# A change to a kernel

A Trainium2 kernel in raw Bass. Each change is traced through the code before it is run; then its result is given, and at the end why.

## The inputs

From the reference program:

~~~python
D_MODEL = 1024
BATCH = 1
SEQ = 256
DEPTH = 1
MIX_WIDTH = D_MODEL
ATT_HEADS = 8
ATT_HEAD_DIM = 64
ATT_W = ATT_HEADS * ATT_HEAD_DIM
ROPE_DIM = ATT_HEAD_DIM // 4
ROPE_THETA = 500000.0
MOBA_BLOCK = 256
MOBA_TOPK = 3
Q_BLOCK = 64
MLSTM_HEADS = 4
MLSTM_QK_DIM = 64
MLSTM_V_DIM = 128
ML_QK_W = MLSTM_HEADS * MLSTM_QK_DIM
ML_V_W = MLSTM_HEADS * MLSTM_V_DIM
MLSTM_CHUNK = 64
D_FF = 4 * D_MODEL
EPS = 1e-6
IN_SPLITS = (ATT_W, ATT_W, ATT_W, ML_QK_W, ML_QK_W, ML_V_W, ML_V_W, MLSTM_HEADS, MLSTM_HEADS)
IN_WIDTH = 3 * ATT_W + 2 * ML_QK_W + 2 * ML_V_W + 2 * MLSTM_HEADS
DEPTH_2 = 2
ATTN_HEADS = 4
HEAD_DIM = 64
ATTN_W = ATTN_HEADS * 2 * HEAD_DIM
ROT_DIM = HEAD_DIM // 4
Q_BLOCK_2 = 128
CONV_W = 512
CONV_K = 31
D_FF_2 = ((int(math.ceil(8 * D_MODEL / 3)) + 255) // 256) * 256
N_BRANCH = 2
Q_OFF = 0
K_OFF = Q_OFF + ATTN_W
V_OFF = K_OFF + ATTN_W
C_OFF = V_OFF + ATTN_W
G_OFF = C_OFF + 2 * CONV_W
N_IN = G_OFF + N_BRANCH * D_MODEL
N_MOD = 6
def setup_inputs(seed=0):
    out = dict(first_inputs(seed))
    for name, value in second_inputs(seed + 1).items():
        if name != "x":
            out[name + "_2"] = value
    return out
def setup_inputs(seed=0):
    import zlib
    import numpy as np
    out = dict(_drawn_inputs(seed))
    spreads = {}
    factors = {'b_igate': 28.357,
     'g_mlstm_out': 3.505,
     'g_mix_post': 3.405,
     'g_mlp_pre': 4.018,
     'g_mlp_post': 4.231,
     'ada_b_2': 3.423,
     'norm1_g_2': 8.0,
     'lambda_q1_2': 6.925,
     'lambda_k1_2': 5.012,
     'subln_g_2': 38.71,
     'dw_conv_b_2': 25.402,
     'conv_ln_g_2': 45.947,
     'conv_ln_b_2': 43.769,
     'norm2_g_2': 8.0,
     'final_g_2': 32.152,
     'lambda_q2_2': 2.698}
    for name, (base, spread) in spreads.items():
        noise = np.random.default_rng([zlib.crc32(name.encode()), seed]).standard_normal(out[name].shape)
        drawn = base * np.exp(spread * noise) if base else spread * noise
        out[name] = __import__('jax').numpy.asarray(drawn.astype(out[name].dtype))
    for name, factor in factors.items():
        out[name] = (out[name] * factor).astype(out[name].dtype)
    return out
~~~

## The kernel

This version passes the check below. Parts that the changes do not touch are left out, as marked.

~~~python
from contextlib import ExitStack
import numpy as np
import concourse.bass as bass
from concourse import mybir
F32 = mybir.dt.float32
F32R = mybir.dt.float32r
I32 = mybir.dt.int32
ALU = mybir.AluOpType
ACT = mybir.ActivationFunctionType
AX = mybir.AxisListType
P = 128
S = 256
TT = S // P
D = 1024
KD = D // P
GF = 512
GT = GF // P
CK = 4
RING = 3
LEAD = 2
EPS = 1e-6
EPS_SUB = 1e-5
QK = 64
SCALE = QK ** -0.5
ATTN_HEADS = 4
FAR = 3e38
TAPS_BEFORE, ROPE_AT, TAPS_AFTER = (13, 13, 9, 12, 7, 12), ("", "", "q", "", "k", ""), (0, 0, 2, 0, 2, 0)
TAPS_PER_UNIT = 9
CONV_END = 5
UNITS = 8
TAPS = 31
MH = 4
LAYERS = 2
MODS = 48
ADA_GROUPS = MODS // GT
ADA_K = 2
ADA_RING = 4
ADA_P = KD // ADA_K
LAMBDA_INIT = [0.8 - 0.6 * float(np.exp(-0.3 * l)) for l in range(LAYERS)]
MAGIC = 1.5 * 2.0 ** 23
TWO_PI = (6.28125, 0.0019350051879882812, 3.0199157663446332e-07)
PI = float(np.float32(np.pi))
BEFORE_PI = 3.1415925
C_ID, C_ROT, C_ONE = 0, P, 2 * P
C_ADD, C_MUL, C_FREQ = 3 * P, 6 * P, 9 * P
C_ALL = 9 * P + 1
# ... lines 47 to 50 left out
    half = QK // 8
# ... lines 52 to 70 left out
    def __init__(self):
        self.n = {}
    def __call__(self, name, by=1):
        self.n[name] = self.n.get(name, 0) + by
        return self.n[name]
    def seen(self, name):
        return self.n.get(name, 0)
class Own:
    def __init__(self, eng, sem, steps):
        self.eng, self.sem, self.steps, self.n, self.last = eng, sem, steps, Tally(), None
    def __call__(self, ins, name=None, value=None):
        name = name or self.steps
        ins.then_inc(self.sem(name), 1)
        self.last = name, value or self.n(name)
        return self.last[1]
    def settle(self):
        self.eng.wait_ge(self.sem(self.last[0]), self.last[1])
def plan(t):
    chunks, groups = [], {}
# ... lines 90 to 125 left out
def two_blocks(nc, t, consts, out):
    chunks, groups = plan(t)
    NCH = len(chunks)
# ... lines 129 to 158 left out
    NROW = 0
# ... lines 160 to 162 left out
    NMOD = LAYERS * MODS
# ... lines 164 to 167 left out
    with ExitStack() as ctx:
        def sb(name, shape, dt=F32, on=ctx):
            return on.enter_context(nc.sbuf_tensor(name, shape, dt))
        def ps(name, shape):
            return ctx.enter_context(nc.psum_tensor(name, shape, F32))
        sems = {}
        def sem(name):
            if name not in sems:
                sems[name] = nc.alloc_semaphore(name)
            return sems[name]
        mm = ps("mm", [P, 4, GF])
        pa = ps("pa", [P, GF])
# ... lines 180 to 183 left out
        ada_raw = sb("ada_raw", [P, ADA_RING, ADA_K, GF])
# ... lines 185 to 190 left out
        sq = sb("sq", [P, KD, S])
        rstd = sb("rstd", [P, 2, S])
# ... lines 193 to 199 left out
        small = sb("small", [P, 24])
        nlam = sb("nlam", [P, LAYERS])
        mixA = ExitStack()
        qk1 = sb("qk1", [P, KD, S], on=mixA)
        v1 = sb("v1", [P, TT, GF], on=mixA)
        early = ExitStack()
        xin = sb("xin", [P, TT, D], on=early)
        early.close()
        mqk = sb("mqk", [P, 4, S], on=mixA)
        mv = sb("mv", [P, TT, GF], on=mixA)
        mo = sb("mo", [P, 4, S], on=mixA)
        wg = sb("wg", [P, KD, 8], on=mixA)
        att = ExitStack()
        att_hi = sb("att_hi", [P, 4, S], F32R, on=att)
        att_lo = sb("att_lo", [P, 4, S], F32R, on=att)
        att.close()
        hng = sb("hng", [P, KD, S], on=mixA)
        gbias = sb("gbias", [4, 2], on=mixA)
        gate = sb("gate", [4, 8, S], on=mixA)
        acol = sb("acol", [P, TT, 4], on=mixA)
        start = ExitStack()
        rows = sb("rows", [P, P], on=start)
        adab = sb("adab", [P, P], on=start)
        cwr = sb("cwr", [P, LAYERS, GF], on=start)
        posi = sb("posi", [1, 2 * S], I32, on=start)
        posf = sb("posf", [1, 2 * S], on=start)
        start.close()
        sA = sb("sA", [P, 2, 3 * P], on=mixA)
        pA = sb("pA", [P, 2, 3 * P], on=mixA)
# ... lines 229 to 247 left out
        sB = sb("sB", [P, 2, 3 * P], on=mixB)
        pB = sb("pB", [P, 2, 3 * P], on=mixB)
        ptB = sb("ptB", [P, 3 * P], on=mixB)
        oB = sb("oB", [P, S], on=mixB)
        mixB.close()
        last = ExitStack()
        outf = sb("outf", [P, KD, S], on=last)
        outt = sb("outt", [P, TT, D], on=last)
        last.close()
        u_hi = sb("u_hi", [P, 32, S], F32R)
        u_lo = sb("u_lo", [P, 32, S], F32R)
        ident = cst[:, C_ID:C_ID + P]
        rot = cst[:, C_ROT:C_ROT + P]
        ones = cst[:, C_ONE:C_ONE + P]
        def pcols(name):
            at, _, tiles = pack[name]
            return parT[:, at:at + tiles]
        def banks(name):
            g = groups[name][0]
            return mm[:, 2 * (g % 2):2 * (g % 2) + 2, :]
        def tile_of(src, f):
            return src[:, f // 2, (f % 2) * S:(f % 2) * S + S]
        def freed(name):
            g = groups[name][0]
            return f"group_free{g % 2}", g // 2 + 1
# ... lines 273 to 275 left out
        def todoB(l):
            return [((l, "in", g), j) for g in (5, 6, 7, 8) for j in range(2)]
        def out_chunks(l):
            return sorted(groups[(l, "out", 0)][1] + groups[(l, "out", 1)][1])
        block = ctx.enter_context(nc.Block())
        @block.sync
        def _(sp):
            sp.dma_start(cst[:, C_ID:C_ID + P], consts[:, C_ID:C_ID + P]).then_inc(sem("identity_loaded"), 16)
            for half in range(2):
                f = slice(half * D // 2, (half + 1) * D // 2)
                for tt in range(TT):
                    sp.dma_start(xin[:, tt, f], t["x"][0, tt * P:tt * P + P, f]).then_inc(sem(f"x_loaded{half}"), 16)
            sp.dma_start(cst[:, P:], consts[:, P:]).then_inc(sem("const_loaded"), 16)
            sp.dma_start(posi[0:1, 0:S], t["positions"]).then_inc(sem("pos_loaded"), 16)
            sp.dma_start(posi[0:1, S:2 * S], t["positions_2"]).then_inc(sem("pos_loaded"), 16)
            j = 0
            for c, (nk, parts) in enumerate(chunks):
                while j < pieces and ada_pos[j] + 3 == c:
                    i, k = j // ADA_P, j % ADA_P * ADA_K
                    if j >= ADA_RING:
                        sp.wait_ge(sem("ada_used"), j - ADA_RING + 1)
                    src = t["ada_w_2"][i // ADA_GROUPS, k * P:(k + ADA_K) * P, i % ADA_GROUPS * GF:(i % ADA_GROUPS + 1) * GF]
                    sp.dma_start(ada_raw[:, j % ADA_RING], src.rearrange("(k p) f -> p k f", p=P)).then_inc(sem(f"ada_loaded{j % ADA_RING}"), 16)
                    j += 1
                if c >= RING:
                    name, value = low_done[c - RING]
                    sp.wait_ge(sem(name), value)
                for at, w, src in parts:
                    sp.dma_start(raw[:, c % RING, 0:nk, at:at + w], src).then_inc(sem(f"raw_loaded{c % RING}"), 16)
            for i in range(4):
                sp.wait_ge(sem("out_ready"), i + 1)
                kh, tt = i // TT, i % TT
                f = slice(kh * GF, kh * GF + GF)
                sp.dma_start(out[0, tt * P:tt * P + P, f], outt[:, tt, f]).then_inc(sem("stored"), 16)
            sp.wait_ge(sem("stored"), 64)
        @block.tensor
        def _(pe):
            n = Tally()
            def bank(i):
                used = n.seen(f"bank{i}")
                n(f"bank{i}")
                if used:
                    pe.wait_ge(sem(f"bank{i}_free"), used)
                return pa if i == "a" else pv[i]
            def full(ins, i):
                ins.then_inc(sem(f"bank{i}_full"), 1)
            def wait(name, by=1):
                pe.wait_ge(sem(name), n(name, by))
            def tile_products(b0, slot, kk, k, tiles, a_hi, a_lo, ends):
                w_hi, w_lo = hi[:, slot], lo[:, slot]
                for f in tiles:
                    o = mm[:, b0 + f // 2, (f % 2) * S:(f % 2) * S + S]
                    fs = slice(f * P, f * P + P)
                    for i, (w, a) in enumerate(((w_hi, a_hi), (w_hi, a_lo), (w_lo, a_hi))):
                        ins = pe.matmul(o, w[:, kk, fs], a[:, k, :], start=(k == 0 and i == 0 and f % 2 == 0),
                                        stop=(ends and i == 2), skip_group_check=True)
                return ins
            def chunk(name, j, a_hi, a_lo, token_major=False, ready=None, per=1):
                g, ids = groups[name]
                c = ids[j]
                nk = chunks[c][0]
                if j == 0 and g >= 2:
                    pe.wait_ge(sem(f"group_free{g % 2}"), g // 2)
                pe.wait_ge(sem(low_done[c][0]), low_done[c][1])
                w_hi, w_lo = hi[:, c % RING], lo[:, c % RING]
                b0 = 2 * (g % 2)
                for kk in range(nk):
                    k = CK * j + kk
                    if ready and k % per == 0:
                        wait(ready)
                    ends = j == len(ids) - 1 and kk == nk - 1
                    if token_major:
                        for tt in range(TT):
                            tok = slice(tt * P, tt * P + P)
                            for i, (a, w) in enumerate(((a_hi, w_hi), (a_lo, w_hi), (a_hi, w_lo))):
                                ins = pe.matmul(mm[:, b0 + tt, :], a[:, k, tok], w[:, kk, :], start=(k == 0 and i == 0),
                                                stop=(ends and i == 2), skip_group_check=True)
                    elif not (name in ahead_of_norm and j == len(ids) - 1):
                        ins = tile_products(b0, c % RING, kk, k, range(GT), a_hi, a_lo, ends)
                if name in ahead_of_norm and j == len(ids) - 1:
                    for pair in range(2):
                        for kk in range(nk):
                            ins = tile_products(b0, c % RING, kk, CK * j + kk, (2 * pair, 2 * pair + 1), a_hi, a_lo, kk == nk - 1)
                        if pair == 0:
                            ins.then_inc(sem("half_done"), 1)
                ins.then_inc(sem("mm_done"), 1)
                if c in ada_at:
                    l, q = ada_at[c]
                    i = l * ADA_GROUPS + q
                    pe.wait_ge(sem("ada_used"), (i + 1) * ADA_P)
                    full(pe.matmul(bank(2)[:], ones, ada_acc[:, i % 2, :], start=True, stop=True), 2)
            def product(name, a_hi, a_lo, **kw):
                for j in range(len(groups[name][1])):
                    chunk(name, j, a_hi, a_lo, **kw)
            def sum_squares():
                bank("a")
                for pair in range(KD // 2):
                    wait("sq_ready")
                    for k in (2 * pair, 2 * pair + 1):
                        ins = pe.matmul(pa[:, 0:S], ones, sq[:, k, :], start=(k == 0), stop=(k == KD - 1))
                full(ins, "a")
            def rope(qk, names="qk"):
                for name in names:
                    for j in range(2):
                        i = 2 * j
                        k = (0 if name == "q" else 4) + 2 * j
                        full(pe.matmul(bank(i)[:], rot, qk[:, k:k + 2, :], start=True, stop=True), i)
            def scores(qk, u):
                b = bank(0)
                r = slice(QK * (u % 2), QK * (u % 2) + QK)
                q, k = qk[r, u // 2, :], qk[r, 4 + u // 2, :]
                pe.matmul(b[:, 0:P], q[:, 0:P], k[:, 0:P], start=True, stop=True)
                full(pe.matmul(b[:, P:3 * P], q[:, P:S], k, start=True, stop=True), 0)
            turned = []
            def turn(p):
                wait("probs_ready")
                b = bank(1)
                turned.append(n.seen("bank1"))
                for i in range(3):
                    ins = pe.transpose(b[:, i * P:(i + 1) * P], p[:, i * P:(i + 1) * P], ident)
                full(ins, 1)
            def apply_v(pt, v, f0, width, r0, last):
                pe.wait_ge(sem("bank1_free"), turned.pop(0))
                b = bank(2) if r0 == 0 else pv[2]
                o = b[r0:r0 + width, :]
                pe.matmul(o[:, 0:S], v[:, 0, f0:f0 + width], pt[:, 0:S], start=True, stop=False, skip_group_check=True)
                ins = pe.matmul(o[:, P:S], v[:, 1, f0:f0 + width], pt[:, S:3 * P], start=False, stop=True, skip_group_check=True)
                if last:
                    full(ins, 2)
            def head_squares():
                wait("hsq_ready")
                full(pe.matmul(bank("a")[:, 0:S], ones, sq[:, 0, :], start=True, stop=True), "a")
            pe.wait_ge(sem("identity_loaded"), 16)
            for j in range(4):
                if j % 2 == 0:
                    pe.wait_ge(sem(f"x_loaded{j // 2}"), 16 * TT)
                i = 2 * (j % 2)
                b = bank(i)
# ... lines 414 to 418 left out
            sum_squares()
            pe.wait_ge(sem("params_loaded"), 16 * (2 + len(srcs[::2])))
            pe.wait_ge(sem("more_params_loaded"), 16 * len(srcs[1::2]))
            b = bank(0)
            pe.transpose(b[:, 0:NROW], rows[0:NROW, :], ident[0:NROW, 0:NROW])
# ... lines 424 to 428 left out
            wait("positions_ready")
            full(pe.matmul(bank(0)[:], ones[0:1, :], posf[0:1, :], start=True, stop=True), 0)
            product(("in", 0), act_hi, act_lo, ready="act_ready")
            chunk(("in", 1), 0, act_hi, act_lo)
            pe.wait_ge(sem(freed(("in", 0))[0]), freed(("in", 0))[1])
            rope(qk1, "q")
            chunk(("in", 1), 1, act_hi, act_lo)
            pe.wait_ge(sem("gate_weights_loaded"), 48)
            b = bank(2)
            for half in range(2):
                for k in range(KD):
                    ins = pe.matmul(b[0:4, half * S:half * S + S], wg[:, k, 4 * half:4 * half + 4], hng[:, k, :],
                                    start=(k == 0 and half == 0), stop=(k == KD - 1), skip_group_check=True)
            full(ins, 2)
            pe.wait_ge(sem(freed(("in", 1))[0]), freed(("in", 1))[1])
            rope(qk1, "k")
            chunk(("in", 2), 0, act_hi, act_lo, token_major=True)
            wait("lam_ready")
            full(pe.matmul(bank(2)[:, 0:LAYERS], ones[0:1, :], lams[0:1, 8:8 + LAYERS], start=True, stop=True), 2)
            wait("rope_done", 4)
            scores(qk1, 0)
            for i in range(UNITS + 1):
                if i < len(todoA):
                    name, j = todoA[i]
                    chunk(name, j, act_hi, act_lo, token_major=name in (("in", 2), ("in", 4)))
                if i + 1 < UNITS:
                    scores(qk1, i + 1)
                if i < UNITS:
# ... lines 457 to 469 left out
            def m_scores(h):
                full(pe.matmul(bank(1)[:], ident[0:4, h:h + 1].to_broadcast([4, P]), gate[:, 2:4, :], start=True, stop=True), 1)
                b = bank(0)
                r = slice(QK * (h % 2), QK * (h % 2) + QK)
                q, k = mqk[r, h // 2, :], mqk[r, 2 + h // 2, :]
                pe.matmul(b[:, 0:S], k[:, 0:P], q, start=True, stop=True)
                full(pe.matmul(b[:, S:3 * P], k[:, P:S], q[:, P:S], start=True, stop=True), 0)
            def m_sums(h):
                wait("mweights_ready")
                b = bank(2)
                w = pA[:, h % 2, :]
                f = slice(h * P, (h + 1) * P)
                pe.matmul(b[:, 0:S], mv[:, 0, f], w[:, 0:S], start=True, stop=False, skip_group_check=True)
                pe.matmul(b[:, P:S], mv[:, 1, f], w[:, S:3 * P], start=False, stop=True, skip_group_check=True)
                pe.matmul(b[:, S:2 * S], ones, w[:, 0:S], start=False, stop=False, skip_group_check=True)
                full(pe.matmul(b[:, S + P:2 * S], ones, w[:, S:3 * P], start=False, stop=True, skip_group_check=True), 2)
# ... lines 486 to 505 left out
            for l in range(LAYERS):
# ... lines 507 to 548 left out
                for j in range(2):
                    for half in range(2):
                        chunk((l, "out", half), j, act_hi, act_lo, ready=None if half else "mixed_split", per=2)
                sum_squares()
                for g in range(11):
                    product((l, "ffn", g), act_hi, act_lo, ready="act_ready" if g == 0 else None)
                product((l, "down", 0), u_hi, u_lo, ready="u_ready", per=2)
                product((l, "down", 1), u_hi, u_lo)
                sum_squares()
            for kh in range(2):
                wait("outf_ready", 4)
                for tt in range(TT):
                    i = 2 * tt
                    b = bank(i)
                    for k in range(4):
                        ins = pe.transpose(b[:, k * P:(k + 1) * P], outf[:, 4 * kh + k, tt * P:tt * P + P], ident)
                    full(ins, i)
        @block.scalar
        def _(act):
            a = Own(act, sem, "act_step")
            n = Tally()
            def wait(name, by=1):
                act.wait_ge(sem(name), n(name, by))
            def full(i):
                wait(f"bank{i}_full")
                return pa if i == "a" else pv[i]
            def split(c):
                if c >= NCH:
                    return
                act.wait_ge(sem(f"raw_loaded{c % RING}"), landed[c])
                if c >= RING:
                    act.wait_ge(sem("mm_done"), c - RING + 1)
                nk = chunks[c][0]
                a(act.activation(hi[:, c % RING, 0:nk, :], raw[:, c % RING, 0:nk, :], ACT.Copy), "hi_done")
            def steps(name):
                for c in groups[name][1]:
                    split(c + LEAD)
            def complete(name):
                act.wait_ge(sem("mm_done"), groups[name][1][-1] + 1)
                return banks(name)
            def evacuate(name, dst, func=ACT.Copy, scale=1.0):
                a(act.activation(dst, complete(name), func, scale=scale), *freed(name))
            loaded = [None]
            def log_tables():
                if loaded[0] != "log":
                    act.preload_act_table_set("natural_log_exp_and_others")
                loaded[0] = "log"
            def other(func):
                loaded[0] = None
                return func
            def rstd_from(width, eps, slot):
                log_tables()
                b = full("a")
                a(act.activation(rstd[:, slot, :], b[:, 0:S], ACT.Ln, scale=1.0 / width, bias=small[:, eps:eps + 1]), "banka_free")
                a.settle()
                a(act.activation(rstd[:, slot, :], rstd[:, slot, :], ACT.Exp, scale=-0.5), "rstd_ready")
            def squares_of_x(ready="x_ready"):
                log_tables()
                for pair in range(KD // 2):
                    wait(ready)
                    k = slice(2 * pair, 2 * pair + 2)
                    a(act.activation(sq[:, k, :], x[:, k, :], ACT.Square), "sq_ready")
            def high_of_norm(src, shift=None):
                for k in range(KD):
                    wait("hf_ready")
                    bias = shift[:, k:k + 1] if shift is not None else 0.0
                    a(act.activation(act_hi[:, k, :], src(k), ACT.Identity, bias=bias), "act_hi_ready")
            def high(src, dst, ready, done, scale=1.0):
                wait(ready)
                a(act.activation(dst, src, ACT.Copy, scale=scale), done)
            def exps(u, s, p):
                wait("max_ready")
                i = u % 2
                for q, (lo_, hi_) in enumerate(((0, P), (P, 3 * P))):
                    a(act.activation(p[:, i, lo_:hi_], s[:, i, lo_:hi_], ACT.Exp, scale=-1.0, bias=small[:, 2 + 2 * i + q:3 + 2 * i + q],
                                     accum_out=small[:, 6 + 2 * i + q:7 + 2 * i + q]), "exp_done")
            def take_turned(pt):
                a(act.activation(pt, full(1)[:, 0:3 * P], ACT.Copy), "bank1_free")
# ... lines 627 to 641 left out
            evacuate(("in", 0), qk1[:, 0:4, :])
            split(groups[("in", 1)][1][0] + LEAD)
            wait("angles_ready")
            a(act.activation(tabs[:, :, :], tabs[:, :, :], other(ACT.Sin)), "tables_ready")
            split(groups[("in", 1)][1][1] + LEAD)
            evacuate(("in", 1), qk1[:, 4:8, :])
            log_tables()
            wait("gates_biased")
            a(act.activation(gate[:, 2, :], gate[:, 1, :], ACT.Abs))
            a.settle()
            a(act.activation(gate[:, 2, :], gate[:, 2, :], ACT.Exp, scale=-1.0))
            a.settle()
            a(act.activation(gate[:, 2, :], gate[:, 2, :], ACT.Ln, bias=1.0), "softplus_ready")
            split(groups[("in", 2)][1][0] + LEAD)
            exps(0, sA, pA)
            for i in range(UNITS + 1):
                if i < len(todoA):
                    name, j = todoA[i]
                    split(groups[name][1][j] + LEAD)
                if i + 1 < UNITS:
                    exps(i + 1, sA, pA)
                if i < UNITS:
                    take_turned(ptA[:, i % 2, :])
# ... lines 665 to 674 left out
            def m_exps(h):
                a(act.activation(bcA[:, h % 2, :], full(1)[:], ACT.Copy), "bank1_free")
                wait("mexp_arg_ready")
                a(act.activation(sA[:, h % 2, :], sA[:, h % 2, :], ACT.Exp), "mexp_done")
                if h >= 2:
                    act.wait_ge(sem("hm_ready"), h - 1)
                a(act.activation(emA[:, h % 2, :], bcA[:, h % 2, S:2 * S], ACT.Exp), "mexp_done")
            def m_norm(h):
                wait("hm_ready")
                a(act.activation(sq[:, 0, :], hmA[:, h % 2, :], ACT.Square), "hsq_ready")
                rstd_from(P, 0, h % 2)
                high(hf[:, h % 2, :], act_hi[:, 4 + h, :], "of_ready", "act_hi_ready")
# ... lines 687 to 722 left out
            steps(("down", 0))
            steps(("down", 1))
            post_norm("down")
            for l in range(LAYERS):
# ... lines 727 to 783 left out
                for g in range(11):
                    steps((l, "ffn", g))
                    a(act.activation(sq[:, 0:2, :], complete((l, "ffn", g))[:, 0, :], other(ACT.Silu)), "silu_gate_ready")
                    high(sq[:, 4:6, :], u_hi[:, 2 * g:2 * g + 2, :], "u_f32_ready", "u_hi_ready")
                for half in range(2):
                    steps((l, "down", half))
            squares_of_x()
            rstd_from(D, 0, 1)
        @block.gpsimd
        def _(pool):
            p = Own(pool, sem, "pool_step")
            def split(c):
                if c not in by_pool:
                    return
                pool.wait_ge(sem("hi_done"), c + 1)
                nk = chunks[c][0]
                p(pool.tensor_tensor(lo[:, c % RING, 0:nk, :], raw[:, c % RING, 0:nk, :], hi[:, c % RING, 0:nk, :].bitcast(F32),
                                     ALU.subtract), "lo_done_p")
            for r, ap, tiles in list(pack.values())[1::2]:
                pool.dma_start(rows[r:r + tiles, :], ap.rearrange("(r p) -> r p", p=P)).then_inc(sem("more_params_loaded"), 16)
            pairs = lamr[:].rearrange("o (l c) i d -> o l c i d", c=2)
            for i, name in enumerate(("lambda_q1_2", "lambda_k1_2", "lambda_q2_2", "lambda_k2_2")):
                for l in range(LAYERS):
                    pool.dma_start(pairs[0:1, l, i // 2, i % 2, :], t[name][l:l + 1, :]).then_inc(sem("lam_loaded"), 16)
            pool.dma_start(wg[:, :, :], t["w_in"][0, :, 3072:3080].rearrange("(k p) f -> p k f", p=P)).then_inc(sem("gate_weights_loaded"), 16)
            pool.dma_start(gbias[:, 0:1], t["b_igate"].rearrange("o h -> h o")).then_inc(sem("gate_weights_loaded"), 16)
            pool.dma_start(gbias[:, 1:2], t["b_fgate"].rearrange("o h -> h o")).then_inc(sem("gate_weights_loaded"), 16)
            for c in range(NCH):
                split(c)
        @block.vector
        def _(dve):
            v = Own(dve, sem, "dve_step")
            n = Tally()
            def wait(name, by=1):
                dve.wait_ge(sem(name), n(name, by))
            def full(i):
                wait(f"bank{i}_full")
                return pv[i]
            def link(ins, name=None, value=None):
                v(ins, name, value)
                v.settle()
            def split(c):
                if c >= NCH or c in by_pool:
                    return
                dve.wait_ge(sem("hi_done"), c + 1)
                nk = chunks[c][0]
                v(dve.tensor_tensor(lo[:, c % RING, 0:nk, :], raw[:, c % RING, 0:nk, :], hi[:, c % RING, 0:nk, :].bitcast(F32),
                                    ALU.subtract), "lo_done_v")
            def ada_columns(c):
                if c not in ada_at:
                    return
                l, q = ada_at[c]
                b = full(2)
                m = hf[:, 0:2, :].rearrange("p a (b c) -> p (a b) c", b=2)
                link(dve.tensor_tensor(m, b[:].rearrange("p (f j) -> p f j", f=GT), ident.unsqueeze(1).to_broadcast([P, GT, P]), ALU.mult), "bank2_free")
                link(dve.tensor_reduce(small[:, 10:14], m, AX.X, ALU.add))
                mc = slice(l * MODS + q * GT, l * MODS + q * GT + GT)
                link(dve.tensor_tensor(modT[:, mc], small[:, 10:14], adabT[:, mc], ALU.add))
# ... lines 842 to 853 left out
            def advance(c):
                split(c + LEAD)
                ada_columns(c - 1)
                for j in range(pieces):
                    if ada_pos[j] == c:
                        ada_piece(j)
            def steps(name):
                for c in groups[name][1]:
                    advance(c)
            def complete(name):
                dve.wait_ge(sem("mm_done"), groups[name][1][-1] + 1)
                return banks(name)
            def low(src, d_hi, d_lo, hi_done, done, scale=None, shift=None):
                wait(hi_done)
                h = d_hi.bitcast(F32)
                if scale is not None:
                    ins = dve.scalar_tensor_tensor(out=d_lo, in0=src, scalar=scale, in1=h, op0=ALU.mult, op1=ALU.subtract)
                elif shift is not None:
                    ins = dve.scalar_tensor_tensor(out=d_lo, in0=src, scalar=shift, in1=h, op0=ALU.add, op1=ALU.subtract)
                else:
                    ins = dve.tensor_tensor(d_lo, src, h, ALU.subtract)
                v(ins, done)
            def normalise(gain, slot, dst, shift=None):
                wait("rstd_ready")
                def low_part(k):
                    low(dst(k), act_hi[:, k, :], act_lo[:, k, :], "act_hi_ready", "act_ready",
                        shift=shift[:, k:k + 1] if shift is not None else None)
# ... lines 881 to 902 left out
            def softmax_max(u, s):
                b = full(0)
                i = u % 2
                for q, (lo_, hi_) in enumerate(((0, P), (P, 3 * P))):
                    v(dve.tensor_tensor_reduce(out=s[:, i, lo_:hi_], in0=b[:, lo_:hi_], in1=cst[:, C_ADD + lo_:C_ADD + hi_], scale=-SCALE,
                                               scalar=FAR, op0=ALU.add, op1=ALU.min, accum_out=small[:, 2 + 2 * i + q:3 + 2 * i + q]),
                      "bank0_free" if q else None)
                v.settle()
                dve.sem_inc(sem("max_ready"), 1)
            def rope(qk, blk, names="qk"):
                for j in [j for j in range(4) if "qqkk"[j] in names]:
                    i = 2 * (j % 2)
                    b = full(i)
                    z = hf[:, 0:2, :]
                    k = slice(2 * j, 2 * j + 2)
                    sn = tabs[:, blk, 0:S].unsqueeze(1).to_broadcast([P, 2, S])
                    cs = tabs[:, blk, S:2 * S].unsqueeze(1).to_broadcast([P, 2, S])
                    v(dve.tensor_tensor(z, b[:].rearrange("p (a s) -> p a s", a=2), sn, ALU.mult), f"bank{i}_free")
                    link(dve.tensor_tensor(qk[:, k, :], qk[:, k, :], cs, ALU.mult))
                    link(dve.tensor_tensor(qk[:, k, :], qk[:, k, :], z, ALU.add), "rope_done")
# ... lines 923 to 946 left out
            v(dve.tensor_scalar(convw[:], full(2)[:, 0:32 * LAYERS * GT].rearrange("p (i j) -> p i j", j=32)[:, :, 0:TAPS], 0.5, None, ALU.mult), "bank2_free")
# ... lines 948 to 953 left out
            link(dve.tensor_tensor(ca[:, 1, :], ca[:, 0, :], pcols("c"), ALU.mult), "c_ready")
            wait("lam_loaded", 16 * 4 * LAYERS)
            link(dve.tensor_tensor(lamp[0:1, :, :], lamr[0:1, :, 0, :], lamr[0:1, :, 1, :], ALU.mult))
            v(dve.tensor_reduce(lams[0:1, 0:4], lamp[0:1, :, :], AX.X, ALU.add), "lam_dots_ready")
# ... lines 958 to 969 left out
            reduce_angles(0, hf[:, 2, :])
            reduce_angles(1, hf[:, 3, :])
            advance(groups[("in", 1)][1][0])
            wait("tables_ready")
            rope(qk1, 0, "q")
            advance(groups[("in", 1)][1][1])
            b = full(2)
            wait("gate_weights_loaded", 48)
            v(dve.tensor_scalar(gate[:, 0, :], b[0:4, 0:S], gbias[:, 0:1], None, ALU.add))
            v(dve.tensor_scalar(gate[:, 1, :], b[0:4, S:2 * S], gbias[:, 1:2], None, ALU.add), "bank2_free")
            v.settle()
            dve.sem_inc(sem("gates_biased"), 1)
            link(dve.memset(gate[:, 7, :], 0.0))
            rope(qk1, 0, "k")
            advance(groups[("in", 2)][1][0])
            link(dve.tensor_copy(nlam[:], full(2)[:, 0:LAYERS]), "bank2_free")
            def gate_rows():
                wait("softplus_ready")
                link(dve.scalar_tensor_tensor(out=gate[:, 3, :], in0=gate[:, 1, :], scalar=0.0, in1=gate[:, 2, :], op0=ALU.min, op1=ALU.subtract))
                link(dve.tensor_tensor_scan(gate[:, 4, :], gate[:, 3, :], gate[:, 7, :], 0.0, ALU.add, ALU.add))
                link(dve.tensor_tensor(gate[:, 5, :], gate[:, 0, :], gate[:, 4, :], ALU.subtract))
                link(dve.tensor_tensor_scan(gate[:, 6, :], gate[:, 5, :], gate[:, 5, :], 0.0, ALU.max, ALU.max))
                link(dve.tensor_scalar(gate[:, 2, :], gate[:, 6, :], -1.0, None, ALU.mult))
                link(dve.tensor_tensor(gate[:, 3, :], gate[:, 2, :], gate[:, 4, :], ALU.subtract), "gate_rows_ready")
            def probs(u, p):
                i = u % 2
                wait("exp_done", 2)
                r = small[:, 14 + 2 * i:16 + 2 * i]
                link(dve.reciprocal(r, small[:, 6 + 2 * i:8 + 2 * i]))
                v(dve.tensor_scalar(p[:, i, 0:P], p[:, i, 0:P], r[:, 0:1], None, ALU.mult))
                v(dve.tensor_scalar(p[:, i, P:3 * P], p[:, i, P:3 * P], r[:, 1:2], None, ALU.mult), "probs_ready")
            def low_of_heads(h):
                low(hf[:, h % 2, :], att_hi[:, h, :], att_lo[:, h, :], "act_hi_ready", "act_ready")
                v.settle()
            softmax_max(0, sA)
            gate_rows()
            for i in range(UNITS + 1):
                if i < UNITS:
                    probs(i, pA)
                if i < len(todoA):
                    name, j = todoA[i]
                    advance(groups[name][1][j])
                if i + 1 < UNITS:
                    softmax_max(i + 1, sA)
                if i % 2 == 1 and i >= 3:
                    low_of_heads(i // 2 - 1)
                if i >= 2 and i % 2 == 0:
                    h = i // 2 - 1
                    v(dve.tensor_copy(hf[:, h % 2, :], full(2)[:, 0:S]), "bank2_free")
# ... lines 1019 to 1022 left out
            def m_args(h):
                dve.wait_ge(sem("bank1_free"), UNITS + h + 1)
                i = h % 2
                v(dve.tensor_scalar(sA[:, i, 0:S], bcA[:, i, 0:S], acol[:, 0, h:h + 1], 0.0, ALU.add, ALU.min))
                v(dve.tensor_scalar(sA[:, i, S:3 * P], bcA[:, i, P:S], acol[:, 1, h:h + 1], 0.0, ALU.add, ALU.min), "mexp_arg_ready")
            def m_weights(h):
                i = h % 2
                wait("mexp_done", 2)
                link(dve.tensor_tensor(sA[:, i, :], sA[:, i, :], cst[:, C_MUL:C_MUL + 3 * P], ALU.mult))
                link(dve.scalar_tensor_tensor(out=pA[:, i, :], in0=full(0)[:, 0:3 * P], scalar=SCALE, in1=sA[:, i, :],
                                              op0=ALU.mult, op1=ALU.mult), "bank0_free")
                dve.sem_inc(sem("mweights_ready"), 1)
            def m_out(h):
                i = h % 2
                b = full(2)
                d = hf[:, 2 + i, :]
                link(dve.tensor_tensor(d, b[:, S:2 * S], emA[:, i, :], ALU.max))
                link(dve.scalar_tensor_tensor(out=d, in0=b[:, S:2 * S], scalar=-1.0, in1=d, op0=ALU.mult, op1=ALU.max))
                link(dve.reciprocal(d, d))
                link(dve.tensor_tensor(hmA[:, i, :], b[:, 0:S], d, ALU.mult), "bank2_free")
                dve.sem_inc(sem("hm_ready"), 1)
            def m_final(h):
                i = h % 2
                wait("rstd_ready")
                link(dve.scalar_tensor_tensor(out=hf[:, 2 + i, :], in0=hmA[:, i, :], scalar=cols[:, 32 + h:33 + h], in1=rstd[:, i, :],
                                              op0=ALU.mult, op1=ALU.mult))
                dve.wait_ge(sem(freed(("in", 5))[0]), freed(("in", 5))[1])
                v(dve.scalar_tensor_tensor(out=hf[:, i, :], in0=mo[:, h, :], scalar=1.0, in1=hf[:, 2 + i, :], op0=ALU.add, op1=ALU.mult), "of_ready", MH + h + 1)
                low(hf[:, i, :], act_hi[:, 4 + h, :], act_lo[:, 4 + h, :], "act_hi_ready", "act_ready")
                v.settle()
            m_args(0)
            m_weights(0)
            for h in range(MH + 1):
# ... lines 1056 to 1062 left out
                if h:
                    m_final(h - 1)
            def post_norm(stage, gain):
                wait("rstd_ready")
                n("half_done")
                for pair in range(KD // 2):
# ... lines 1069 to 1088 left out
            steps(("down", 0))
            steps(("down", 1))
            post_norm("down", pcols("g_mlp_post"))
            def update(name, half, gain):
                src = banks(name)
                for f in range(GT):
                    if half and f == 0:
                        wait("half_done")
                    elif f == (2 if half else 0):
                        complete(name)
                    k = GT * half + f
                    ins = dve.scalar_tensor_tensor(out=x[:, k, :], in0=tile_of(src, f), scalar=gain[:, k:k + 1], in1=x[:, k, :],
                                                   op0=ALU.mult, op1=ALU.add)
                    v(ins, *(freed(name) if f == GT - 1 else ()))
                    if f % 2:
                        v.settle()
                        dve.sem_inc(sem("x_ready"), 1)
            for l in range(LAYERS):
# ... lines 1107 to 1119 left out
                def taps(count):
                    for _ in range(count):
                        next(conv, None)
# ... lines 1123 to 1129 left out
                def low_of_head(h):
                    low(hf[:, h % 2, :], o_hi[:, h, :], o_lo[:, h, :], "o_hi_ready", "o_ready")
                    v.settle()
                def gate_branch(branch, half):
                    at = (8 if branch == "conv" else 0) + 4 * half
                    g = gates[:, at:at + 4, :]
                    link(dve.scalar_tensor_tensor(out=g, in0=g, scalar=1.0, in1=complete((l, branch, half)).rearrange("p b (a s) -> p (b a) s", a=2),
                                                  op0=ALU.add, op1=ALU.mult), *freed((l, branch, half)))
                for i in range(UNITS + 2):
# ... lines 1139 to 1160 left out
                        link(dve.tensor_scalar(hf[:, 2, :], full(2)[:, 0:S], 1.0 / GF, None, ALU.mult), "bank2_free")
# ... lines 1162 to 1165 left out
                        link(dve.tensor_copy(oB[:], full(2)[:, 0:S]), "bank2_free")
# ... lines 1167 to 1171 left out
                    if i == CONV_END + 2:
                        wait("rstd_ready")
                        for k in range(GT):
                            v(dve.scalar_tensor_tensor(out=cacc[:, k, :], in0=cacc[:, k, :], scalar=pcols(("lng", l))[:, k:k + 1], in1=rstd[:, 1, :],
# ... lines 1176 to 1181 left out
                    if i % 2 == 1 and i >= 3:
                        h = (i - 3) // 2
                        wait("rstd_ready")
                        v(dve.scalar_tensor_tensor(out=hf[:, h % 2, :], in0=oB[:], scalar=cols[:, 36 + l:37 + l], in1=rstd[:, h % 2, :],
                                                   op0=ALU.mult, op1=ALU.mult), "on_ready")
# ... lines 1187 to 1203 left out
                for g in range(11):
# ... lines 1205 to 1209 left out
                    k = slice(2 * g, 2 * g + 2)
                    low(sq[:, 4:6, :], u_hi[:, k, :], u_lo[:, k, :], "u_hi_ready", "u_ready")
                    v.settle()
                link(dve.tensor_scalar(gate2, mod[5], 1.0, None, ALU.add))
                for half in range(2):
                    steps((l, "down", half))
                    update((l, "down", half), half, gate2)
            wait("rstd_ready")
            gain = pcols("final")
            for k in range(KD):
                v(dve.scalar_tensor_tensor(out=outf[:, k, :], in0=x[:, k, :], scalar=gain[:, k:k + 1], in1=rstd[:, 1, :],
                                           op0=ALU.mult, op1=ALU.mult), "outf_ready")
            for kh in range(2):
                for tt in range(TT):
                    link(dve.tensor_copy(outt[:, tt, kh * GF:kh * GF + GF], full(2 * tt)[:]), f"bank{2 * tt}_free")
                    dve.sem_inc(sem("out_ready"), 1)
_INS = ["x", "positions", "g_mix_pre", "w_in", "b_igate", "b_fgate", "g_mlstm_out", "w_out", "g_mix_post", "g_mlp_pre",
        "w_up", "w_down", "g_mlp_post", "c_2", "positions_2", "ada_w_2", "ada_b_2", "norm1_g_2", "w_in_2",
        "lambda_q1_2", "lambda_k1_2", "lambda_q2_2", "lambda_k2_2", "subln_g_2", "w_attn_o_2", "dw_conv_w_2",
        "dw_conv_b_2", "conv_ln_g_2", "conv_ln_b_2", "w_conv_o_2", "w_out_2", "norm2_g_2", "w_ffn_in_2",
        "w_ffn_out_2", "final_g_2"]
def kernel(**inputs):
# ... lines 1232 to 1237 left out
    for name in _INS:
        a = _np.ascontiguousarray(inputs[name])
        arrays[f"in_{name}_dram"] = a
        aps[name] = nc.dram_tensor(f"in_{name}_dram", a.shape, _mybir.dt.from_np(a.dtype), kind="ExternalInput").ap()
    c = constants()
    arrays["constants_dram"] = c
    consts = nc.dram_tensor("constants_dram", c.shape, _mybir.dt.float32, kind="ExternalInput").ap()
    out = nc.dram_tensor("out_0_dram", (1, S, D), _mybir.dt.float32, kind="ExternalOutput").ap()
# ... lines 1246 to 1249 left out
~~~

## The check

Each version is built for the chip and then run in the instruction-level simulator with its race detector on. The run must end, and the outputs must be finite and agree with the reference within bounds. A version can fail by a data race, a semaphore race, a deadlock, NaN or inf, wrong values, a read of memory that it has not written, or a refusal by the build. The simulator fills memory that was never written with NaN and refuses most reads of bytes that still belong to an earlier tile.

## Change 1, to the kernel above

~~~diff
--- before.py
+++ after.py
@@ -303,8 +303,8 @@
                 for at, w, src in parts:
                     sp.dma_start(raw[:, c % RING, 0:nk, at:at + w], src).then_inc(sem(f"raw_loaded{c % RING}"), 16)
             for i in range(4):
-                sp.wait_ge(sem("out_ready"), i + 1)
                 kh, tt = i // TT, i % TT
+                sp.wait_ge(sem(f"out_ready{kh}"), tt + 1)
                 f = slice(kh * GF, kh * GF + GF)
                 sp.dma_start(out[0, tt * P:tt * P + P, f], outt[:, tt, f]).then_inc(sem("stored"), 16)
             sp.wait_ge(sem("stored"), 64)
@@ -553,16 +553,30 @@
                 for g in range(11):
                     product((l, "ffn", g), act_hi, act_lo, ready="act_ready" if g == 0 else None)
                 product((l, "down", 0), u_hi, u_lo, ready="u_ready", per=2)
-                product((l, "down", 1), u_hi, u_lo)
-                sum_squares()
-            for kh in range(2):
-                wait("outf_ready", 4)
+                if l < LAYERS - 1:
+                    product((l, "down", 1), u_hi, u_lo)
+                    sum_squares()
+            def token_major(kh, to):
+                wait("outf_ready", GT)
                 for tt in range(TT):
-                    i = 2 * tt
-                    b = bank(i)
-                    for k in range(4):
-                        ins = pe.transpose(b[:, k * P:(k + 1) * P], outf[:, 4 * kh + k, tt * P:tt * P + P], ident)
-                    full(ins, i)
+                    b = bank(to[tt])
+                    for k in range(GT):
+                        ins = pe.transpose(b[:, k * P:(k + 1) * P], outf[:, GT * kh + k, tt * P:tt * P + P], ident)
+                    full(ins, to[tt])
+            last_product = (LAYERS - 1, "down", 1)
+            for j in range(len(groups[last_product][1])):
+                chunk(last_product, j, u_hi, u_lo)
+                if j == 3:
+                    token_major(0, (0, 2))
+            bank("a")
+            for pair in range(KD // 2):
+                wait("sq_ready")
+                for k in (2 * pair, 2 * pair + 1):
+                    for tt in range(TT):
+                        ins = pe.matmul(pa[:, tt:tt + 1], sq[:, k, tt * P:tt * P + P], ones[:, 0:1], start=(k == 0 and tt == 0),
+                                        stop=(k == KD - 1), skip_group_check=True)
+            full(ins, "a")
+            token_major(1, (1, "a"))
         @block.scalar
         def _(act):
             a = Own(act, sem, "act_step")
@@ -596,12 +610,12 @@
             def other(func):
                 loaded[0] = None
                 return func
-            def rstd_from(width, eps, slot):
+            def rstd_from(width, eps, slot, n=S):
                 log_tables()
                 b = full("a")
-                a(act.activation(rstd[:, slot, :], b[:, 0:S], ACT.Ln, scale=1.0 / width, bias=small[:, eps:eps + 1]), "banka_free")
+                a(act.activation(rstd[:, slot, 0:n], b[:, 0:n], ACT.Ln, scale=1.0 / width, bias=small[:, eps:eps + 1]), "banka_free")
                 a.settle()
-                a(act.activation(rstd[:, slot, :], rstd[:, slot, :], ACT.Exp, scale=-0.5), "rstd_ready")
+                a(act.activation(rstd[:, slot, 0:n], rstd[:, slot, 0:n], ACT.Exp, scale=-0.5), "rstd_ready")
             def squares_of_x(ready="x_ready"):
                 log_tables()
                 for pair in range(KD // 2):
@@ -788,7 +802,10 @@
                 for half in range(2):
                     steps((l, "down", half))
             squares_of_x()
-            rstd_from(D, 0, 1)
+            rstd_from(D, 0, 1, TT)
+            a.settle()
+            for tt, i in enumerate((1, "a")):
+                a(act.activation(outt[:, tt, GF:], full(i)[:], ACT.Copy, scale=rstd[:, 1, tt:tt + 1]), "out_ready1")
         @block.gpsimd
         def _(pool):
             p = Own(pool, sem, "pool_step")
@@ -1214,15 +1231,12 @@
                 for half in range(2):
                     steps((l, "down", half))
                     update((l, "down", half), half, gate2)
+                    if l == LAYERS - 1:
+                        for k in range(GT * half, GT * half + GT):
+                            v(dve.tensor_scalar(outf[:, k, :], x[:, k, :], pcols("final")[:, k:k + 1], None, ALU.mult), "outf_ready")
             wait("rstd_ready")
-            gain = pcols("final")
-            for k in range(KD):
-                v(dve.scalar_tensor_tensor(out=outf[:, k, :], in0=x[:, k, :], scalar=gain[:, k:k + 1], in1=rstd[:, 1, :],
-                                           op0=ALU.mult, op1=ALU.mult), "outf_ready")
-            for kh in range(2):
-                for tt in range(TT):
-                    link(dve.tensor_copy(outt[:, tt, kh * GF:kh * GF + GF], full(2 * tt)[:]), f"bank{2 * tt}_free")
-                    dve.sem_inc(sem("out_ready"), 1)
+            for tt in range(TT):
+                v(dve.tensor_scalar(outt[:, tt, 0:GF], full(2 * tt)[:], rstd[:, 1, tt:tt + 1], None, ALU.mult), "out_ready0")
 _INS = ["x", "positions", "g_mix_pre", "w_in", "b_igate", "b_fgate", "g_mlstm_out", "w_out", "g_mix_post", "g_mlp_pre",
         "w_up", "w_down", "g_mlp_post", "c_2", "positions_2", "ada_w_2", "ada_b_2", "norm1_g_2", "w_in_2",
         "lambda_q1_2", "lambda_k1_2", "lambda_q2_2", "lambda_k2_2", "subln_g_2", "w_attn_o_2", "dw_conv_w_2",
~~~

### Trace

1. The hunks in order.
   - Sync: `out_ready` becomes `out_ready0` and `out_ready1`, waited with `tt + 1`.
   - Tensor: for the last layer, `(l, "down", 1)` and `sum_squares()` move out of the loop. `token_major(0, (0, 2))` goes in after chunk j = 3. The norm sum becomes N = 1 matmuls into `pa[:, 0:2]`. `token_major(1, (1, "a"))` follows.
   - Scalar, `rstd_from`: a width argument `n`.
   - Scalar, end: `rstd_from(D, 0, 1, TT)`, a settle, then two Copy activations from banks 1 and a into `outt[:, tt, GF:]`.
   - Vector: in the last layer, after each `update`, four `tensor_scalar` writes to `outf`. At the end, two `tensor_scalar` ops from banks 0 and 2 into `outt[:, tt, 0:GF]`.

2. Stores. i = 0, 1 wait `out_ready0` >= 1, 2, and i = 2, 3 wait `out_ready1` >= 1, 2. DVE raises the first twice and ACT the second twice, each in program order on one engine, each attached to the writing instruction. The final wait for 64 equals 4 × 16. This closes.

3. Chunk counts for the down product. `D_FF_2` is 2816, which is 22 tiles of 128. With `CK = 4` that suggests six chunks, 4+4+4+4+4+2 (`plan` is left out). `chunk` reads `u_hi[:, k]` with `k = CK * j + kk`, so j = 0 reads tiles 0..3, j = 3 reads 12..15, and the last reads 20, 21.

4. Could PE and DVE deadlock at j = 3? PE waits for four `outf_ready`. DVE gives them after `update((1, "down", 0), ...)`, which needs only the last chunk of down 0. DVE then enters `steps` for down 1 and produces the later low parts. The splits for the first two chunks of down 1 were made in the steps of down 0 (`split(c + LEAD)`), and later ones come after the `outf` writes. No cycle appears.

5. Where does `outf` live? The allocations read `mixB.close()`, `last = ExitStack()`, `outf = sb("outf", [P, KD, S], on=last)`, `outt = sb("outt", [P, TT, D], on=last)`, `last.close()`, then `u_hi = sb("u_hi", [P, 32, S], F32R)`. Nothing is allocated between `last.close()` and `u_hi`. The released space is reused, as the code intends with `early` and `start`. So `u_hi` starts at the address of `outf`. A tile of S fp32 values is 1024 bytes. `outf` is 8192 bytes, equal to `u_hi[:, 0:8]`. `outt` is the next 8192 bytes, equal to `u_hi[:, 8:16]`.

6. Before the change, `outf` was written after the last `wait("rstd_ready")`. That follows `sum_squares()`, which PE issued after all of down 1, so every read of `u_hi` was over. Now the first `outf` write comes after `update` of half 0. Is it ordered after down 1 reads `u_hi[:, 0:4]`?

7. Trace with L as the last chunk of `(1, "down", 0)`. DVE's `update` calls `complete(name)`, a wait for `mm_done` >= L + 1, so down 0 is finished. It does four `scalar_tensor_tensor` ops on `x`, settling after f = 1 and f = 3 on its own semaphore. Then come `outf[:, 0, :]` to `outf[:, 3, :]`. No further wait on PE stands there. The last advance had `split(L + 2)`, which waits `hi_done` >= L + 3. ACT gives that after `mm_done` >= L + 2 - 3 + 1 = L. Neither covers chunk L + 1.

8. PE meanwhile runs chunk L + 1 (j = 0 of down 1). It waits on `group_free` of its own pair, given by an earlier group, and on the low part of its chunk, made in the steps of down 0. It then issues 4 × 4 × 3 = 48 matmuls that read `u_hi[:, 0:4]` and `u_lo[:, 0:4]`. Its completion is `mm_done` L + 2, which DVE does not await before writing `outf`.

9. Is there some other edge from PE to DVE? `outf_ready` goes the other way and orders the `outf` write before the transpose at j = 3. That makes PE's transposes safe but says nothing of PE's earlier matmuls. So the write of bytes of `u_hi[:, 0:4]` and chunk 0's read of them are unordered. The engines are independent and ordered only by semaphores, as the Trainium skill's architecture overview states. Timing gives no cover either: 48 matmuls of 256 columns last several microseconds while DVE needs only four short ops before its first write. Real overwriting of tiles 2 and 3 before they are read is likely.

10. The second half: `update` of down 1 takes f = 0, 1 on `half_done` if that name is in `ahead_of_norm` (its setting is left out), and f = 2 on `complete`. The writes of `outf[:, 4:8]` come after all four, so down 1 is finished. `outt` writes follow `rstd_ready` or `bank1_full`, both after down 1. These close.

11. PSUM. `bank("a")` waits for the earlier uses. The first N = 1 matmul has start and clears the bank's bits over all quadrants, column 1 then overwrites on k = 0 and accumulates later, as the skill's PSUM page describes for `first_mm`. Column tt holds per-token sums, with `sq[:, k, tok]` as the stationary operand giving 128 output partitions. `token_major(1)` waits `banka_free`, raised by the Ln, before overwriting `pa`. Banks 0 and 2 are read by DVE and not reused.

12. Numbers. `outf` is x times gain, transposed to tokens, and then scaled by `rstd[:, 1, tt]`, a per-partition token factor. That is the same product reordered. ACT settles after the Exp before using it as `scale`, and DVE waits on `rstd_ready`. An ACTIVATE accepts `[128,1]` scale pointers according to the ScalarE page. Whether the builder accepts one with Copy is not shown, a small risk.

13. Weighing. The only fault established is in steps 5 to 9: DVE's early `outf[:, 0:4]` writes land on `u_hi[:, 0:4]` while down 1's first chunk reads it, with nothing ordering them on any schedule. Wrong values would follow from it, but the race detector should report first. The forecast is a data race.

Verdict before the run: it fails with a data race (chance of passing: 5 in 100).

### Result

The version failed with a data race.

~~~text
RaceCondition: Single-core race (core 0)
WRITE(outf) without proper synchronization with prior op READ(u_hi) which is PE instruction #7854, but this WRITE is only synchronized with PE instructions through #7842.
Prior Instruction I-9096 :  PE Matmult out=[dt.float32@mm_set+1792:[[2048, 128], [1, 256]]] in=[dt.float32r@u_hi_set:[[8192, 128], [1, 256]], dt.float32r@lo_set+384:[[6144, 128], [1, 128]]] start_tensor_calc=False stop_tensor_calc=False tile_size=(128, 128) tile_position=(0, 0) 
Current Instruction I-13389 : DVE TensorScalarPtr out=[dt.float32@outf_set:[[2048, 128], [1, 256]]] in=[dt.float32@x_set:[[2048, 128], [1, 256]], dt.float32@parT_set+44:[[110, 128], [1, 1]]] op0=AluOpType.mult reverse0=False op1=AluOpType.bypass reverse1=False apply_transpose=False is_tensor_scalar_addr=False is_scalar_tensor_tensor=False is_tensor_tensor_scan=False negate_second_output=False  update:S[outf_ready]++1
~~~

## Trying a fix

Steps 5 to 9 found this. PE #7854 is the twelfth matmul after #7842: kk = 0, f = 3, the `w_lo` product, last reader of `u_hi[:, 0]`. The DVE write is `outf[:, 0, :]`. The repair can supply a wait for chunk j = 0 of the last down product.

~~~diff
--- before.py
+++ after.py
@@ -1233,4 +1233,5 @@
                     update((l, "down", half), half, gate2)
                     if l == LAYERS - 1:
+                        dve.wait_ge(sem("mm_done"), groups[(l, "down", 1)][1][0] + 1)
                         for k in range(GT * half, GT * half + GT):
                             v(dve.tensor_scalar(outf[:, k, :], x[:, k, :], pcols("final")[:, k:k + 1], None, ALU.mult), "outf_ready")
~~~

Chunk j = 0 alone reads `u_hi[:, 0:4]`, so the wait covers every overlapping read. It should not deadlock: that chunk's low part was started two chunks earlier, and its `group_free` comes from an earlier group; it needs no `outf_ready`. For half 1 the wait already holds. Remaining risks lie in what the race hid: the ScalarE count of `bank1_full`, which rests on left-out lines, and the Copy with a tensor `scale`. Both look likely to hold. Chance of passing: 85 in 100.

The patched version passed the check.

The pass confirms the cause and, in the same run, the rest of the change; the patched version was not run on a chip. The patch cures the fault and gives up the overlap of the first `outf` writes with chunk j = 0. Bytes for `outf` apart from `u_hi` would also mend it, given room. "covers every overlapping read" holds for `outf[:, 0:4]` only: j = 1 reads `u_hi[:, 4:8]`, under `outf[:, 4:8]`, which the second `update`'s `complete` orders. The `bank1_full` risk rested on left-out lines.

## Why change 1 failed

The aliasing decides the case: a write to reused bytes must be ordered after the last read of the other tensor there, and `outf_ready` orders PE after DVE, never the reverse. The base kernel wrote `outf` only after `rstd_ready`, which follows `sum_squares()`.

The fault could show on a chip too (not run): the Trainium skill's architecture overview says engines run in parallel and are ordered only by semaphores, so DVE could overwrite `u_hi` tiles that PE has yet to read.

The trace in hindsight. The forecast was right, and by the real cause. Steps 5 to 9 decided it: step 5 placed `outf` on `u_hi[:, 0:8]`, and step 7 found that DVE waits only for `mm_done` >= L + 1.

Step 3 rested on `plan`, left out. Step 7's `split(L + 2)` waits on DVE only if that chunk is not in `by_pool`, also left out; either way it does not cover chunk L + 1. Step 9's timing and its "likely" overwriting are estimates, not run.

The patched version keeps the Copy with `scale=rstd[:, 1, tt:tt + 1]` that step 12 doubted, and it passes, so the builder accepts that form and the check finds its values within bounds. The race hid no second fault that the check can see.

To carry over. When a change moves a write to an earlier point, find which other buffer shares those bytes, as after an `ExitStack` close, and check that the writer waits for the last earlier reader of the overlapping bytes, not merely for the previous product.
